# A change to a kernel

A Trainium2 kernel in raw Bass. Each change is traced through the code before it is run; then its result is given, and at the end why.

## The inputs

From the reference program:

~~~python
D_MODEL = 1024
BATCH = 1
SEQ = 1024
DEPTH = 1
GRID_W = 64
CTX_LEN = 256
EPS = 1e-6
DA_HEADS = 4
DA_D = 64
DA_DV = 2 * DA_D
ROPE_AXIS_DIM = DA_D // 2
ROPE_THETA = 10000.0
Q_BLOCK = 128
GDN_HEADS = 4
GDN_DK = 128
GDN_DV = 128
CONV_K = 3
CHUNK = 64
N_EXPERTS = 16
EXPERT_FF = 1024
CAP_FACTOR = 2
DA_QK = DA_HEADS * 2 * DA_D
DA_V = DA_HEADS * DA_DV
GDN_QK = GDN_HEADS * GDN_DK
GDN_V = GDN_HEADS * GDN_DV
GDN_QKV = 2 * GDN_QK + GDN_V
GDN_AB = 2 * 2 * GDN_HEADS
D_MIX = DA_V + GDN_V
IN_SPLIT_POINTS = (DA_QK, 2 * DA_QK, 2 * DA_QK + DA_V, 2 * DA_QK + DA_V + GDN_QKV, 2 * DA_QK + DA_V + GDN_QKV + GDN_V)
IN_COLS = 2 * DA_QK + DA_V + GDN_QKV + GDN_V + GDN_AB
SSM_WIDTH = D_MODEL // 2
SSM_GROUP = 16
SSM_GROUPS = SSM_WIDTH // SSM_GROUP
SSM_STATE = 64
N_HEADS = 8
HEAD_DIM = 64
ATTN_WIDTH = N_HEADS * HEAD_DIM
KV_DIM = HEAD_DIM
IDX_HEADS = 4
IDX_DIM = 64
INDEX_TOPK = 256
N_BRANCH = 2
D_FF = -(-8 * D_MODEL // (3 * 256)) * 256
RMS_EPS = 1e-6
DT_MIN = 1e-3
def setup_inputs(seed=0):
    out = dict(first_inputs(seed))
    for name, value in second_inputs(seed + 1).items():
        if name != "x":
            out[name + "_2"] = value
    return out
def setup_inputs(seed=0):
    import zlib
    import numpy as np
    out = dict(_drawn_inputs(seed))
    spreads = {}
    factors = {'b_mod': 3.756,
     'norm1_g': 3.579,
     'gdn_norm_g': 4.614,
     'lam_q1': 6.201,
     'lam_k1': 2.882,
     'lam_q2': 8.0,
     'lam_k2': 5.76,
     'da_subln_g': 4.333,
     'norm2_g': 4.183,
     'norm1_g_2': 5.786,
     'A_re_2': 64.0,
     'A_im_2': 33.184,
     'log_dt_2': 35.656,
     'B_re_2': 47.48,
     'B_im_2': 47.736,
     'C_re_2': 45.928,
     'C_im_2': 47.12,
     'b_glu_2': 48.995,
     'q_norm_g_2': 8.0,
     'k_norm_g_2': 8.0,
     'idx_k_norm_g_2': 8.0,
     'norm2_g_2': 3.576}
    for name, (base, spread) in spreads.items():
        noise = np.random.default_rng([zlib.crc32(name.encode()), seed]).standard_normal(out[name].shape)
        drawn = base * np.exp(spread * noise) if base else spread * noise
        out[name] = jnp.asarray(drawn.astype(out[name].dtype))
    for name, factor in factors.items():
        out[name] = (out[name] * factor).astype(out[name].dtype)
    return out
~~~

## The kernel

This version passes the check below. Parts that the changes do not touch are left out, as marked.

~~~python
from contextlib import ExitStack
import numpy as np
import concourse.bass as bass
from concourse import mybir
F32 = mybir.dt.float32
U32 = mybir.dt.uint32
I32 = mybir.dt.int32
I32 = mybir.dt.int32
ALU = mybir.AluOpType
ACT = mybir.ActivationFunctionType
AX = mybir.AxisListType.X
P = 128
D = 1024
KD = D // P
L = 1024
LC = 256
LA = LC + L
TC, TL, TA = LC // P, L // P, LA // P
EPS = 1e-6
BIG = 1e30
DAH, DAD, DAV = 4, 64, 128
GH, GD = 4, 128
NE, CAP, FF = 16, 128, 1024
SG, SP, SN = 32, 16, 64
CH = 8
NCH = L // CH
HEADS, HD = 8, 64
# ... lines 28 to 31 left out
def constant_tables():
# ... lines 33 to 41 left out
    axis, within = d // 32, d % 32
    inv = 10000.0 ** (-(2.0 * (within % 16)) / 32.0)
# ... lines 44 to 53 left out
    rope = {"cos": np.cos(ang), "sin": np.sin(ang)}
# ... lines 55 to 61 left out
class Arena:
    def __init__(self, tensor, words):
        self.tensor, self.words, self.used = tensor, words, {}
    def take(self, name, *shape, high=False):
        n = int(np.prod(shape))
        if high:
            at = self.words - n
            for a, b in sorted(self.used.values(), reverse=True):
                if b <= at:
                    break
                at = min(at, a - n)
        else:
            at = 0
            for a, b in sorted(self.used.values()):
                if at + n <= a:
                    break
                at = max(at, b)
        assert at >= 0 and at + n <= self.words, f"{name}: {at + n} of {self.words} words"
        assert name not in self.used, name
        self.used[name] = (at, at + n)
        v = self.tensor[:, at:at + n]
        if len(shape) > 1:
            axes = [f"a{i}" for i in range(len(shape))]
            v = v.rearrange(f"p ({' '.join(axes)}) -> p {' '.join(axes)}", **dict(zip(axes[:-1], shape)))
        return v
    def give(self, *names):
        for name in names:
            del self.used[name]
class Steps:
    def __init__(self, eng, sem, base=0):
        self.eng, self.sem, self.n = eng, sem, base
# ... lines 93 to 98 left out
def broadcast_rows(ap, n=P):
    return ap.partition_broadcast(n)
def row_of(vec):
    return vec.rearrange("(a n) -> a n", a=1)
def stage_entry(e):
    nc, A, ps = e.nc, e.arena, e.ps
    cc = A.take("cc", 2, KD)
    e.silu_c = A.take("silu_c", KD, 2)
    room = A.take("w_ring", 3, KD, 512)
# ... lines 108 to 113 left out
    ss = A.take("ss", TA)
    e.w_da, e.s_wda = A.take("w_da", 2, KD, 512, high=True), [e.keep_sem(f"da_w{i}") for i in range(2)]
    w_mod = e.in_["w_mod"][0].rearrange("(k p) n -> p k n", p=P)
    w_in = e.in_["w_in"][0].rearrange("(k p) n -> p k n", p=P)
    s_c, s_in, s_tab = e.sem("en_c"), e.keep_sem("en_in"), e.sem("en_tab")
    s_w, s_x = [e.sem(f"en_w{i}") for i in range(4)], [e.sem(f"en_x{i}") for i in range(TA)]
    s_silu, s_mm, s_row, s_mt, s_own, s_mod = (e.sem(f"en_{n}") for n in ("silu", "mm", "row", "mt", "own", "mod"))
    s_sq, s_rs, s_rt, s_xn, s_tr, s_eva, s_evd = (e.sem(f"en_{n}") for n in ("sq", "rs", "rt", "xn", "tr", "eva", "evd"))
    NA = 4
    bank = lambda t, half: 4 + (2 * t + half) % 4
    with nc.Block() as block:
# ... lines 125 to 201 left out
        def _(dve):
            step = Steps(dve, s_own)
            def normalise(t):
                if t % 2:
                    dve.wait_ge(s_x[t], 16)
                    step(nc.vector.tensor_tensor_reduce(out=junk2, in0=xa[:, t], in1=xa[:, t], scale=1.0, scalar=0.0, op0=ALU.mult, op1=ALU.add,
                                                        accum_out=ss[:, t:t + 1]))
# ... lines 209 to 221 left out
            dve.wait_ge(s_in, 32)
# ... lines 223 to 227 left out
            nc.vector.tensor_tensor(e.scale1, e.scale1, g1.unsqueeze(2).broadcast_to([P, KD, 2]), ALU.mult).then_inc(s_mod, 1)
# ... lines 229 to 235 left out
def stage_da_project(e):
    nc, A = e.nc, e.arena
    e.qT = A.take("qT", DAH, L)
    e.kT = A.take("kT", DAH, LA)
    e.v = A.take("v", TA, DAH * DAV)
    w, s_w = e.w_da, e.s_wda
    rope = A.take("rope", 2, L)
    raw = A.take("raw", 3, 512)
    tmp = A.take("rope_tmp", 2, 512)
    w_in = e.in_["w_in"][0].rearrange("(k p) n -> p k n", p=P)
    NC = 8
    wm, acc, row = A.take("w_rows", 2, KD, 512), A.take("row_acc", 2, 512), A.take("row_out", 2, 512)
# ... lines 248 to 253 stand in the diff
    for m in range(DAH):
        tasks += [("q", 0, m, s, n) for s, n in TOKEN_RANGES[1:]]
    for m in range(DAH):
        tasks += [("k", 1, m, s, n) for s, n in TOKEN_RANGES]
    tasks += [("v", 2, t, t * P, P) for t in range(TA)]
    first = {c: min(i for i, t in enumerate(tasks) if t[1] == c) for c in range(3)}
    last_of = {c: max(i for i, t in enumerate(tasks) if t[1] == c) for c in range(3)}
    roped = [i for i, t in enumerate(tasks) if t[0] in "qk" and t[3] >= LC]
    s_rope, s_mm, s_raw, s_swap, s_done, s_own = (e.sem(f"dap_{n}") for n in ("rope", "mm", "raw", "swap", "done", "own"))
    with nc.Block() as block:
        @block.sync
# ... lines 265 to 270 stand in the diff
                        sp.wait_ge(s_acc, c - 1)
                    sp.dma_start(wm[:, c % 2], w_mod[:, :, 2 * D + 512 * c:2 * D + 512 * c + 512]).then_inc(s_wm[c % 2], 16)
# ... lines 273 to 275 left out
                if c >= 2:
                    d = c - 2
                    sp.wait_ge(s_rev, d + 1)
                    sp.dma_start(e.rows_dram[d // 2:d // 2 + 1, 512 * (d % 2):512 * (d % 2) + 512], row[0:1, d % 2]).then_inc(e.s_rowst[d % 2], 16)
        @block.tensor
        def _(pe):
            def swap(r):
# ... lines 283 to 285 left out
                nc.tensor.matmul(e.ps[:, 4 + r % 2, :], e.const("swap"), raw[:, r % 3], start=True, stop=True).then_inc(s_swap, 1)
# ... lines 287 to 327 left out
        def _(dve):
            part = Steps(dve, s_part)
            def row_part(r):
                c, half = divmod(r, 2)
# ... lines 332 to 345 left out
            def row_out(c):
                dve.wait_ge(s_rmm, c + 1)
                if c >= 2:
                    dve.wait_ge(e.s_rowst[c % 2], 16 * (c // 2))
# ... lines 350 to 357 left out
            for r, i in enumerate(roped):
                kind, c, m, s, n = tasks[i]
                o = s - LC
                dst = e.qT[:, m, o:o + n] if kind == "q" else e.kT[:, m, s:s + n]
                dve.wait_ge(s_raw, i + 1)
                nc.vector.tensor_tensor(tmp[:, 0], raw[:, r % 3], rope[:, 0, o:o + n], ALU.mult).then_inc(s_own, 1)
                dve.wait_ge(s_swap, r + 1)
                nc.vector.tensor_tensor(tmp[:, 1], e.ps[:, 4 + r % 2, :], rope[:, 1, o:o + n], ALU.mult).then_inc(s_own, 1)
                dve.wait_ge(s_own, 2 * r + 2)
                nc.vector.tensor_tensor(dst, tmp[:, 0], tmp[:, 1], ALU.add).then_inc(s_done, 1)
                row_part(r)
                if r % 2 and r >= 3:
# ... lines 370 to 467 stand in the diff
                nc.scalar.activation(pr[:, i % SLOTS, m], scores(m), ACT.Exp, bias=mx[:, i % SLOTS, m, 1:2], scale=SC,
# ... lines 469 to 498 stand in the diff
            dve.wait_ge(s_lam2, 1)
            step(nc.vector.tensor_tensor(lam[:, 4:5], lam[:, 3:4], lam[:, 2:3], ALU.subtract))
# ... lines 501 to 515 stand in the diff
                step(nc.vector.reciprocal(v[:, 2:4], v[:, 0:2]))
# ... lines 517 to 551 stand in the diff
    e.gqT = A.take("gqT", GH, L)
    e.gkT = A.take("gkT", GH, LA)
    e.gvt = A.take("gvt", TA, GH * GD)
    e.g = A.take("g", TA, 8)
    e.lnb = A.take("lnb", TA, 8)
    e.g_small = A.take("g_small", 6, TA, 8)
    Gs, Ts, Bi, Kd, Eg, EgT = (e.g_small[:, i] for i in range(6))
    grow = A.take("g_rowsb", 2, P)
    e.rows_d, e.s_rows = nc.dram_tensor("gd_rows", (2, TA * 8, P), F32).ap(), e.keep_sem("gp_rows")
    wab = A.take("w_ab", KD, 16)
    vT = A.take("vT", 2, LA)
    w, s_w = e.w_gdn, e.s_wgdn
    xc = A.take("conv_in", 2, LA + 4)
    cw = A.take("conv_w", 3, NB)
    rw = A.take("ab_rows", 2, 8)
    abt = A.take("ab", TA, 16)
    abn = A.take("abn", TA, 16)
    sq = A.take("sq", 2, 512)
    NI = 4
    inv = A.take("inv", NI, 512)
    w_in = e.in_["w_in"][0].rearrange("(k p) n -> p k n", p=P)
    V = lambda b, sh: (xc[:, b, sh:sh + LC], xc[:, b, LC + 2 + sh:LC + 2 + sh + L])
    names = ("in", "taps", "mm", "raw", "conv", "silu", "own", "sq", "ss", "ln", "inv", "nrm", "tr", "tok",
# ... lines 575 to 580 stand in the diff
    raw_of = lambda m: 2 * min(m + 1, GH) + 3 * max(m + 1 - GH, 0)
    NQ = len(qkv)
    norms = [(m, r) for m in range(2 * GH) for r in range(3) if m >= GH or r > 0]
    first = lambda m, r: r == (0 if m >= GH else 1)
    dst_of = lambda m: (e.gqT, e.gkT)[m // GH][:, m % GH] if m < 2 * GH else vT[:, m % 2]
# ... lines 586 to 588 left out
    with nc.Block() as block:
        @block.sync
        def _(sp):
            def small():
                with nc.allow_non_contiguous_dma("vectors by channel"):
                    for i in range(3):
                        sp.dma_start(cw[:, i], e.in_["conv_w"][0, i].rearrange("(m p) -> p m", p=P)).then_inc(s_in, 16)
                sp.dma_start(rw[:, 0], broadcast_rows(e.in_["a_log"][0].rearrange("a b -> (a b)"))).then_inc(s_in, 16)
                sp.dma_start(rw[:, 1], broadcast_rows(e.in_["dt_bias"][0].rearrange("a b -> (a b)"))).then_inc(s_in, 16)
# ... lines 598 to 610 left out
        def _(pe):
# ... lines 612 to 639 left out
                nc.tensor.matmul(e.ps[:, 5, 80:160], e.const("ones"), e.g, start=True, stop=True).then_inc(s_cum, 1)
            def rows():
# ... lines 642 to 649 stand in the diff
                nc.tensor.matmul(e.ps[:, 6 + i % 2, 0:n], e.const("ones"), sq[:, i % 2, 0:n], start=True, stop=True).then_inc(s_ss, 1)
            for i, (m, r) in enumerate(qkv):
# ... lines 652 to 661 left out
                    squares_sum(i - 10)
                if r == 0 and m - 2 >= 2 * GH:
# ... lines 664 to 669 stand in the diff
                    sums()
                elif r == 0 and m == 9:
# ... lines 672 to 675 left out
        def _(act):
# ... lines 677 to 682 left out
            def square(i):
# ... lines 684 to 686 left out
                if i >= 2:
                    act.wait_ge(s_ss, i - 1)
                nc.scalar.activation(sq[:, i % 2, 0:n], dst_of(m)[:, s - base(m):s - base(m) + n], ACT.Square).then_inc(s_sq, 1)
            def root(i):
                n = ranges[norms[i][1]][1]
                act.wait_ge(s_ss, i + 1)
# ... lines 693 to 698 stand in the diff
            for i, (m, r) in enumerate(qkv):
                s, n = ranges[r]
# ... lines 701 to 704 left out
                nc.scalar.activation(xc[:, m % 2, at:at + n], e.ps[:, i % 4, 0:n], ACT.Copy).then_inc(s_raw, 1)
# ... lines 706 to 711 left out
                if r == 2 and m == 5:
                    act.wait_ge(s_abo, 3)
                    nc.scalar.activation(abn, abn, ACT.Exp).then_inc(s_ao, 1)
                    act.wait_ge(s_ao, 2)
                    nc.scalar.activation(abn, abn, ACT.Ln, bias=e.const("ones")[:, 0:1]).then_inc(s_ao, 1)
# ... lines 717 to 726 left out
        def _(dve):
            step, abst = Steps(dve, s_own), Steps(dve, s_abo)
            z, zb = abt[:, :, 0:8], abt[:, :, 8:16]
            def logits_in():
# ... lines 731 to 733 left out
                nc.vector.scalar_tensor_tensor(out=abn, in0=abt, scalar=-1.0, in1=abt, op0=ALU.mult, op1=ALU.min).then_inc(s_abo, 1)
                abst.n += 1
            def decays():
# ... lines 737 to 740 left out
                nc.vector.tensor_tensor(e.lnb, zb, abn[:, :, 8:16], ALU.subtract)
                abst(nc.vector.tensor_tensor(z, z, abn[:, :, 0:8], ALU.add))
                abst(nc.vector.tensor_scalar(rw[:, 0], rw[:, 0], -1.0, None, ALU.mult))
                nc.vector.tensor_tensor(e.g, z, rw[:, 0].unsqueeze(1).broadcast_to([P, TA, 8]), ALU.mult).then_inc(s_g, 1)
            def tables():
                dve.wait_ge(s_cum, 1)
                for d in range(2):
                    abst(nc.vector.tensor_copy(Gs[:, :, 4 * d:4 * d + 4], e.ps[:, 5, 40 * d:40 * d + 40].rearrange("p (a b) -> p a b", b=4)))
                nc.vector.tensor_copy(Ts, e.ps[:, 5, 80:160].rearrange("p (a b) -> p a b", b=8)).then_inc(s_tab, 1)
# ... lines 750 to 757 stand in the diff
                    n = min(4, TA - 4 * g)
                    dve.wait_ge(s_tr, 3 * h + g + 1)
                    nc.vector.tensor_copy(e.gvt[:, 4 * g:4 * g + n, h * GD:(h + 1) * GD],
                                          e.ps[:, turn_bank(3 * h + g), 0:n * P].rearrange("p (a b) -> p a b", b=P)).then_inc(s_tok, 1)
            def normalise(i):
# ... lines 763 to 765 left out
                v = inv[:, i % NI, 0:n]
                step(nc.vector.reciprocal(v, v))
# ... lines 768 to 771 left out
            for m in range(NB):
# ... lines 773 to 778 stand in the diff
                D2 = (d[:, 0:LC], d[:, LC:LA]) if m >= GH else (None, d)
# ... lines 780 to 795 left out
                elif m == 6:
                    decays()
                elif m == 8:
                    tables()
                if m >= 4:
                    for i in range(raw_of(m - 5) if m > 4 else 0, raw_of(m - 4)):
# ... lines 802 to 808 stand in the diff
    GR = A.take("f_rows", 4, GH, P)
# ... lines 810 to 817 left out
    A.give("hT", "w_gdn")
    XTB = A.take("f_xtb", 2, TA - 4, GH, 64, high=True)
    BK.append(A.take("f_bk1", 32, 32, high=True))
# ... lines 821 to 824 left out
    S = A.take("f_state", 2, 2, GH, P)
# ... lines 826 to 829 left out
    groups = ((0, 4), (4, 8), (8, TA))
    rows_d = e.rows_d
    e.gate_dram = nc.dram_tensor("gate_scratch", (GH, P, L), F32).ap()
    blk_d, inv_d, invt_d = (nc.dram_tensor(f"gd_{n}", (3, P, 1024), F32).ap() for n in ("blk", "inv", "invt"))
# ... lines 834 to 849 left out
    turned, kt_tr = e.sem("gd_turned"), both("kttr")
# ... lines 851 to 853 left out
    own, passed, pstep, third = e.sem("gd_own"), e.sem("gd_passed"), e.sem("gd_pstep"), e.sem("gd_third")
# ... lines 855 to 863 left out
    with nc.Block() as block:
        @block.sync
        def _(sp):
# ... lines 867 to 900 left out
            def inverses(g):
# ... lines 902 to 907 left out
                for d in range(2):
                    straight, turn = (inv_d, invt_d) if d == 0 else (invt_d, inv_d)
# ... lines 910 to 1198 left out
        def _(dve):
            TT = nc.vector.tensor_tensor
            step, pst = Steps(dve, own), Steps(dve, pstep)
            def turn(g):
                lo, hi = groups[g]
                if g >= 1:
                    dve.wait_ge(blk_st[g - 1], 128)
                dve.wait_ge(nb, 2 * hi)
                for b in range(4):
                    ins = nc.vector.transpose(TB[q32(b), 0:GH * (hi - lo)].rearrange("p u c -> p (u c)"),
                                              Y[q32(b), 1, lo:hi, :, q32(b)].rearrange("p s h c -> p (s h) c"))
                ins.then_inc(turned, 1)
# ... lines 1211 to 1284 left out
def stage_gdn_out(e):
    nc, A = e.nc, e.arena
# ... lines 1287 to 1293 left out
    sq = A.take("gsq", 2, GH * GD)
    ss = A.take("gss", TL, GH)
    s_in, s_gate, s_sq, s_ss, s_rt, s_own, s_y, s_tr, s_silu, s_ev = (
        e.sem(f"go_{n}") for n in ("in", "gate", "sq", "ss", "rt", "own", "y", "tr", "silu", "ev"))
    h4 = lambda v: v.rearrange("p (h n) -> p h n", h=GH)
# ... lines 1299 to 1356 left out
def stage_out_router(e):
    nc, A, ps = e.nc, e.arena, e.ps
# ... lines 1359 to 1368 left out
    ss = A.take("ss", TL)
    sm = A.take("r_small", 3, TL)
    pr = A.take("r_probs", TL, NE)
# ... lines 1372 to 1374 left out
    s_mm, s_x1, s_x1a, s_sq, s_var, s_rt, s_own, s_h2, s_tr, s_hT, s_lg, s_mx, s_ex, s_pr, s_at, s_gain = (
# ... lines 1376 to 1378 left out
    cat = lambda k: e.catA[:, k] if k < 4 else e.catB[:, k - 4]
    with nc.Block() as block:
# ... lines 1381 to 1402 left out
        def _(pe):
            def turn(t):
                pe.wait_ge(s_h2, t + 1)
                if t:
                    pe.wait_ge(s_hT, t)
                for k in range(KD):
                    ins = nc.tensor.transpose(ps[:, 4 + k // 4, (k % 4) * P:(k % 4 + 1) * P], h2[:, t % 2, k * P:(k + 1) * P], e.ident)
                ins.then_inc(s_tr, 1)
# ... lines 1411 to 1437 left out
        def _(act):
            def squares(t):
                act.wait_ge(s_x1, 2 * (t + 1))
                if t:
                    act.wait_ge(s_sq, t)
                nc.scalar.activation(junk, x1[:, t], ACT.Square, accum_out=ss[:, t:t + 1]).then_inc(s_sq, 1)
# ... lines 1444 to 1446 left out
            def turned(t):
                act.wait_ge(s_tr, t + 1)
                if t >= 2:
                    act.wait_ge(s_lg, t - 1)
                nc.scalar.activation(h2T[:, t % 2], ps[:, 4:6, :].rearrange("p a (b c) -> p (a b) c", c=P), ACT.Copy).then_inc(s_hT, 1)
# ... lines 1452 to 1504 left out
def stage_choose(e):
    nc, A, ps = e.nc, e.arena, e.ps
    e.q_small, e.Bn, e.Cn = A.take("q_small", 40, SG // 2), A.take("Bn", 2, SG // 2, SP), A.take("Cn", 2, 4, P)
    H = 2 * NE
# ... lines 1509 to 1511 left out
    back = A.take("back", 2, CAP)
    both = A.take("both", 4, NE)
    s_max, s_idx, s_rep, s_f, s_tr, s_own = (e.sem(f"ch_{n}") for n in ("max", "idx", "rep", "f", "tr", "own"))
# ... lines 1515 to 1518 left out
    with nc.Block() as block:
# ... lines 1520 to 1553 left out
        def _(pe):
            pe.wait_ge(s_f, 1)
            low, high = e.ident[0:H, 0:NE], e.ident[0:H, NE:H]
# ... lines 1557 to 1561 left out
def stage_experts(e):
    nc, A, ps = e.nc, e.arena, e.ps
# ... lines 1564 to 1579 left out
    J, AR, AI, DT = SG // 2, 0, 1, 2
# ... lines 1581 to 1643 left out
            def turn(rows, signal):
                for k in range(KD):
                    ins = nc.tensor.transpose(ps[:, 6 + k // 4, (k % 4) * P:(k % 4 + 1) * P], rows.rearrange("p (m k) -> p k m", k=KD)[:, k], e.ident)
                ins.then_inc(signal, 1)
# ... lines 1648 to 1710 left out
            def output(i, first):
                dve.wait_ge(s_ht, i + 1)
                if not first:
                    dve.wait_ge(s_d, 2 * i)
                nc.vector.tensor_copy(hT, ps[:, 6:8, :].rearrange("p a (b c) -> p (a b) c", c=P)).then_inc(s_hT, 1)
                if not first:
                    dve.wait_ge(s_y, i)
                nc.vector.tensor_copy(gcol, e.gateT[:, bass.ds(i, 1)]).then_inc(s_gc, 1)
                dve.wait_ge(s_gc, i + 1)
                dve.wait_ge(s_d, 2 * i + 2)
                if not first:
                    dve.wait_ge(s_out, 16 * i)
                nc.vector.scalar_tensor_tensor(out=y, in0=ps[:, 4:6, :].rearrange("p a b -> p (a b)"), scalar=gcol, in1=e.rows[:, 3],
                                               op0=ALU.mult, op1=ALU.mult).then_inc(s_y, 1)
# ... lines 1725 to 1731 left out
    nc, A, ps = e.nc, e.arena, e.ps
# ... lines 1733 to 1738 left out
    ss = A.take("ss", 2, TL)
# ... lines 1740 to 1745 left out
    s_own, s_sq, s_s1, s_var, s_rt, s_n, s_tr, s_ev = (e.sem(f"bt_{n}") for n in ("own", "sq", "s1", "var", "rt", "n", "tr", "ev"))
# ... lines 1747 to 1760 left out
            def squares(t):
                act.wait_ge(s_x[t], 16)
                if t >= 4:
                    act.wait_ge(s_s1, t - 3)
                nc.scalar.activation(x2[:, t % 4], x[:, t], ACT.Square, scale=D ** -0.5, accum_out=ss[:, 0, t:t + 1]).then_inc(s_sq, 1)
# ... lines 1766 to 1768 left out
            def turned(t):
                for j in range(2):
                    act.wait_ge(s_tr, 2 * t + j + 1)
                    nc.scalar.activation(e.hT2[:, 4 * j:4 * j + 4, t * P:(t + 1) * P],
                                         ps[:, (2 * t + j) % 8, :].rearrange("p (a b) -> p a b", b=P), ACT.Copy).then_inc(s_ev, 1)
# ... lines 1774 to 1842 left out
def stage_project2(e):
    nc, A, ps = e.nc, e.arena, e.ps
# ... lines 1845 to 1852 left out
    J = SG // 2
    e.Wr, e.nWi = A.take("Wr", J, (CH + 1), SP), A.take("nWi", J, (CH + 1), SP)
    e.Bc = A.take("Bc", 2, J, SP)
    room = w.rearrange("p a b c -> p (a b c)")
# ... lines 1857 to 1860 left out
    q, Bn, Cn, s_in = e.q_small, e.Bn, e.Cn, e.s_small
# ... lines 1862 to 1865 left out
    G = 15
    gain = A.take("gain", G, HD)
    sq = A.take("sq", 2, G * HD)
# ... lines 1869 to 1871 left out
    ss = A.take("ss", TL, G)
    A.give("V", "Cc", "powers", "ssm_tmp", "ssm_tmp2")
    e.hd = A.take("hd", 8, L)
    s_own, s_act, s_ct, s_c, s_v, s_u, s_uo, s_ang = (e.sem(f"st_{n}") for n in ("own", "act", "ct", "c", "v", "u", "uo", "ang"))
    s_gain, s_sq, s_ss, s_var, s_rt, s_n, s_tr, s_tev = (e.sem(f"hd_{n}") for n in ("in", "sq", "ss", "var", "rt", "n", "tr", "ev"))
# ... lines 1877 to 1952 left out
            def squares(t):
                if t >= 2:
                    act.wait_ge(s_ss, t - 1)
                act.wait_ge(s_ev, TL + t + 1)
                nc.scalar.activation(sq[:, t % 2], r[:, t, 0:G * HD], ACT.Square).then_inc(s_sq, 1)
# ... lines 1958 to 1994 left out
            def exp(out, x):
                n = out.shape[1]
                k, rest, p = (q[:, 30 + 2 * i:30 + 2 * i + n] for i in range(3))
                magic = 12582912.0
                hi = 0.693359375
                lo = float(np.log(2.0) - hi)
                step(TS(rest, x, 88.0, -87.0, ALU.min, ALU.max))
                step(TS(k, rest, float(1 / np.log(2.0)), magic, ALU.mult, ALU.add))
                step(TS(k, k, -magic, None, ALU.add))
                step(STT(out=rest, in0=k, scalar=-hi, in1=rest, op0=ALU.mult, op1=ALU.add))
                step(STT(out=rest, in0=k, scalar=-lo, in1=rest, op0=ALU.mult, op1=ALU.add))
                c = [1.0]
                for i in range(1, 9):
                    c.append(c[-1] / i)
                step(TS(p, rest, c[8], None, ALU.mult))
                for i in range(7, 0, -1):
                    step(STT(out=p, in0=p, scalar=c[i], in1=rest, op0=ALU.add, op1=ALU.mult))
                step(TS(p, p, 1.0, None, ALU.add))
                step(TS(k, k, 127.0, float(2 ** 23), ALU.add, ALU.mult))
                step(nc.vector.tensor_copy(rest.bitcast(I32), k))
                step(TT(out, p, rest, ALU.mult))
# ... lines 2016 to 2118 left out
def stage_ssm(e):
    nc, A, ps = e.nc, e.arena, e.ps
    J = SG // 2
# ... lines 2122 to 2146 left out
    room = e.w_p2.rearrange("p a b c -> p (a b c)")
# ... lines 2148 to 2150 left out
    s_in, s_own, s_rep, s_k, s_ke, s_mz, s_sh, s_v, s_vd, s_S, s_y, s_yo, s_tr, s_tro, s_d, s_a8, s_pown = (
        e.sem(f"ss_{n}") for n in ("in", "own", "rep", "k", "ke", "mz", "sh", "v", "vd", "S", "y", "yo", "tr", "tro", "d", "a8", "pown"))
# ... lines 2153 to 2320 left out
            def scores(lo, hi):
                for n in range(lo, hi):
                    i, c, h = idx_tasks[n]
                    wd = min(512, (i + 1) * P - c)
                    dst = B(i)[:, c:c + wd]
                    wi = e.rv[:, i, HD + h:HD + h + 1]
                    dve.wait_ge(s_rel, n + 1)
                    if h == 0:
                        nc.vector.tensor_scalar(dst, rel[:, n % 2, 0:wd], wi, None, ALU.mult).then_inc(s_acc, 1)
                    else:
                        dve.wait_ge(s_acc, n)
                        nc.vector.scalar_tensor_tensor(out=dst, in0=rel[:, n % 2, 0:wd], scalar=wi, in1=dst, op0=ALU.mult, op1=ALU.add).then_inc(s_acc, 1)
# ... lines 2333 to 2373 left out
        ins = nc.vector.tensor_scalar(junk[j][:, 0:b.shape[-1]], b, cand.bitcast(F32)[:, j:j + 1], 0.0, ALU.is_ge, ALU.add, accum_out=count[:, j:j + 1])
# ... lines 2375 to 2386 left out
        step(nc.vector.scalar_tensor_tensor(out=cand, in0=cand, scalar=1 << (n - 1), in1=drop, op0=ALU.bitwise_xor, op1=ALU.bitwise_xor))
# ... lines 2388 to 2390 left out
    cand, _, count, room, rank, equal = tiles
# ... lines 2392 to 2396 left out
    step(nc.vector.scalar_tensor_tensor(out=equal[:, 0:w], in0=rank[:, 0:w], scalar=room[:, j:j + 1], in1=equal[:, 0:w], op0=ALU.is_le, op1=ALU.mult))
    step(nc.vector.scalar_tensor_tensor(out=b, in0=b, scalar=t, in1=equal[:, 0:w], op0=ALU.is_gt, op1=ALU.add))
def stage_glu(e):
    nc, A, ps = e.nc, e.arena, e.ps
# ... lines 2401 to 2414 left out
    NI = len(idx_tasks) // 2
    s_im, s_rel, s_acc = (e.sem(f"gx_{n}") for n in ("mm", "rel", "acc"))
    s_mm, s_sg, s_y, s_own = (e.sem(f"gl_{n}") for n in ("mm", "sg", "y", "own"))
    steps = [(m, n) for m in range(4) for n in range(2)]
# ... lines 2419 to 2473 left out
            def scores(lo, hi):
                for n in range(lo, hi):
                    i, c, h = idx_tasks[n]
                    wd = min(512, (i + 1) * P - c)
                    dst = B(i)[:, c:c + wd]
                    wi = e.rv[:, i, HD + h:HD + h + 1]
                    dve.wait_ge(s_rel, n + 1)
                    if h == 0:
                        nc.vector.tensor_scalar(dst, rel[:, n % 2, 0:wd], wi, None, ALU.mult).then_inc(s_acc, 1)
                    else:
                        dve.wait_ge(s_acc, n)
                        nc.vector.scalar_tensor_tensor(out=dst, in0=rel[:, n % 2, 0:wd], scalar=wi, in1=dst, op0=ALU.mult, op1=ALU.add).then_inc(s_acc, 1)
# ... lines 2486 to 2504 left out
    nc, A, ps = e.nc, e.arena, e.ps
# ... lines 2506 to 2511 left out
    pr = A.take("pr", 2, L)
    pT = A.take("pT", 2, TL, P)
    sm = A.take("sm", 2, 3, HEADS)
    on = A.take("on", 2, HEADS * HD)
# ... lines 2516 to 2521 left out
    s_own, s_sel, s_bias = (e.sem(f"sp_{n}") for n in ("own", "sel", "bias"))
    s_lg, s_pm, s_ex, s_tr, s_pT, s_pv, s_on, s_ot, s_o = (e.sem(f"sp_{n}") for n in ("lg", "pm", "ex", "tr", "pT", "pv", "on", "ot", "o"))
# ... lines 2524 to 2587 left out
            def output(a, n):
                pe.wait_ge(s_on, a + 1)
                pe.wait_ge(s_pT, n)
                for k in range(4):
                    ins = nc.tensor.transpose(ps[:, 4, k * P:(k + 1) * P], on[:, a % 2, k * P:(k + 1) * P], e.ident)
                ins.then_inc(s_ot, 1)
# ... lines 2594 to 2607 left out
            def turned(n):
                a, i, h = heads[n]
                act.wait_ge(s_tr, n + 1)
                if n >= 2:
                    act.wait_ge(s_pv, n - 1)
                nc.scalar.activation(pT[:, n % 2, 0:i + 1], ps[:, 4:6, :].rearrange("p a (b c) -> p (a b) c", c=P)[:, 0:i + 1], ACT.Copy).then_inc(s_pT, 1)
            def output(a):
                act.wait_ge(s_ot, a + 1)
                i = turns[a]
                nc.scalar.activation(e.yaT[:, :, i * P:(i + 1) * P], ps[:, 4, :].rearrange("p (a b) -> p a b", b=P), ACT.Copy).then_inc(s_o, 1)
# ... lines 2618 to 2676 left out
    nc, A, ps = e.nc, e.arena, e.ps
# ... lines 2678 to 2684 left out
    steps = [(m, n) for m in range(KD) for n in range(2)]
# ... lines 2686 to 2725 left out
    nc, A, ps = e.nc, e.arena, e.ps
# ... lines 2727 to 2735 left out
    ss = A.take("ss", TL)
    s_x = [e.sem(f"o2_xin{i}") for i in range(2)]
    s_g = [e.sem(f"o2_g{i}") for i in range(2)]
    s_mm, s_x3, s_x4, s_sq, s_var, s_rt, s_own, s_h, s_tr, s_ev = (e.sem(f"o2_{n}") for n in ("mm", "x3", "x4", "sq", "var", "rt", "own", "h", "tr", "ev"))
# ... lines 2740 to 2760 left out
            def turn(t):
                pe.wait_ge(s_h, t + 1)
                if t >= 2:
                    pe.wait_ge(s_ev, 2 * (t - 1))
                for k in range(KD):
                    ins = nc.tensor.transpose(ps[:, 4 + 2 * (t % 2) + k // 4, (k % 4) * P:(k % 4 + 1) * P], h[:, t % 2, k * P:(k + 1) * P], e.ident)
                    if k % 4 == 3:
                        ins.then_inc(s_tr, 1)
# ... lines 2769 to 2782 left out
            def squares(t):
                act.wait_ge(s_x4, t + 1)
                if t:
                    act.wait_ge(s_sq, t)
                nc.scalar.activation(junk, e.x4[:, t], ACT.Square, accum_out=ss[:, t:t + 1]).then_inc(s_sq, 1)
# ... lines 2788 to 2790 left out
            def turned(t):
                for j in range(2):
                    act.wait_ge(s_tr, 2 * t + j + 1)
                    nc.scalar.activation(e.hT3[:, 4 * j:4 * j + 4, t * P:(t + 1) * P], ps[:, 4 + 2 * (t % 2) + j, :].rearrange("p (a b) -> p a b", b=P), ACT.Copy).then_inc(s_ev, 1)
# ... lines 2795 to 2828 left out
def stage_ffn_up(e):
    nc, A, ps = e.nc, e.arena, e.ps
# ... lines 2831 to 2839 left out
    half = lambda k0, n0: e.hT3[:, k0:k0 + 4, n0:n0 + 512]
    B11, B12, B21, B22 = half(0, 0), half(0, 512), half(4, 0), half(4, 512)
    room = e.x4.rearrange("p a (b n) -> p (a b) n", n=512)
# ... lines 2843 to 2847 left out
    X, Y, Z, W = (lambda q, i=i: ps[:, 4 * (q % 2) + i, :] for i in range(4))
# ... lines 2849 to 2955 left out
def stage_ffn_down(e):
    nc, A, ps = e.nc, e.arena, e.ps
# ... lines 2958 to 2974 left out
    s_o = [e.keep_sem(f"fd_o{i}") for i in range(4)]
# ... lines 2976 to 2981 left out
    X, Z = 0, 4
# ... lines 2983 to 3111 left out
def build(nc, in_, out):
    e = Env()
    e.nc, e.in_, e.out = nc, in_, out
    with ExitStack() as ctx:
        words = 53100
        tensor = ctx.enter_context(nc.sbuf_tensor("arena", [P, words], F32))
        e.ps = ctx.enter_context(nc.psum_tensor("psum", [P, 8, 512], F32))
        e.arena = Arena(tensor, words)
# ... lines 3120 to 3123 left out
        e.ident = e.const("ident")
# ... lines 3125 to 3127 left out
        e.catA = e.arena.take("catA", 4, L)
        e.hT = e.arena.take("hT", KD, LA)
        e.keep_sem = nc.alloc_semaphore
        e.keep_sem = nc.alloc_semaphore
        for stage in STAGES:
            own = []
            e.sem = lambda name: own.append(nc.alloc_semaphore(name)) or own[-1]
# ... lines 3135 to 3139 left out
    tables, _, rope = constant_tables()
# ... lines 3141 to 3155 left out
~~~

## The check

Each version is built for the chip and then run in the instruction-level simulator with its race detector on. The run must end, and the outputs must be finite and agree with the reference within bounds. A version can fail by a data race, a semaphore race, a deadlock, NaN or inf, wrong values, a read of memory that it has not written, or a refusal by the build. The simulator fills memory that was never written with NaN and refuses most reads of bytes that still belong to an earlier tile.

## Change 1, to the kernel above

~~~diff
--- before.py
+++ after.py
@@ -248,6 +248,7 @@
     w_mod = e.in_["w_mod"][0].rearrange("(k p) n -> p k n", p=P)
     e.rows_dram, e.s_rowst = nc.dram_tensor("mod_rows", (4, D), F32).ap(), [e.keep_sem(f"dap_rowst{i}") for i in range(2)]
     bm = e.catA[0:1]
+    e.lamv, e.sub, e.s_lam = A.take("lamv", 4, DAD, high=True), A.take("subln", 1, high=True), e.keep_sem("da_lamin")
     s_bm = e.sem("dap_bm")
     s_wm, s_acc, s_part, s_rmm, s_rev = [e.sem(f"dap_wm{i}") for i in range(2)], *(e.sem(f"dap_{n}") for n in ("acc", "part", "rmm", "rev"))
     tasks = []
@@ -265,6 +266,10 @@
         def _(sp):
             sp.dma_start(rope, e.in_["rope"].rearrange("p (a n) -> p a n", a=2)).then_inc(s_rope, 16)
             sp.dma_start(bm.rearrange("p a n -> p (a n)"), e.in_["b_mod"][:, 2 * D:6 * D]).then_inc(s_bm, 16)
+            for j, name in enumerate(("lam_q1", "lam_k1", "lam_q2", "lam_k2")):
+                sp.dma_start(e.lamv[:, j], broadcast_rows(e.in_[name][0])).then_inc(e.s_lam, 16)
+            with nc.allow_non_contiguous_dma("a vector by channel"):
+                sp.dma_start(e.sub, e.in_["da_subln_g"][0].rearrange("(p a) -> p a", a=1)).then_inc(e.s_lam, 16)
             for c in range(NC + 2):
                 if c < NC:
                     if c >= 2:
@@ -370,98 +375,92 @@
                     row_out(r // 2 - 1)
                 dve.wait_ge(s_done, r + 1)
             row_out(NC - 1)
-    A.give("w_da", "rope", "raw", "rope_tmp", "w_rows", "row_acc", "row_out", "silu_c")
+    A.give("w_da", "rope", "raw", "rope_tmp", "w_rows", "row_acc", "silu_c")
 def stage_da(e):
     nc, A, ps = e.nc, e.arena, e.ps
     SLOTS = 3
     e.w_gdn, e.s_wgdn = A.take("w_gdn", 2, KD, 256, high=True), [e.keep_sem(f"gp_w{i}") for i in range(2)]
+    e.o_da, e.ss_da = A.take("o", TL, DAH * DAV), A.take("ss", TL, DAH)
     pr = A.take("probs", SLOTS, 2, LA)
     aT = A.take("aT", 2, TA, P)
-    o = A.take("o", TL, DAH * DAV)
+    o, ss, lamv, sub = e.o_da, e.ss_da, e.lamv, e.sub
     mx = A.take("mx", SLOTS, 2, 2)
     sm = A.take("sm", SLOTS + 1, 4)
-    lamv = A.take("lamv", 4, DAD)
     lam = A.take("lam", 8)
-    sub = A.take("subln", 1)
-    sq = A.take("sq", 2, DAH * DAV)
-    ss = A.take("ss", TL, DAH)
+    sq = A.take("sq", 2, DAV)
     steps = [(t, h) for t in range(TL) for h in range(DAH)]
     N = len(steps)
-    COLS = ((0, 512), (512, 512), (1024, 256))
+    CHUNKS = ((0, 1024, 256), (0, 0, 512), (1, 0, 512), (0, 512, 512), (1, 512, 512), (1, 1024, 256))
     GROUPS = [range(g, min(g + 4, TA)) for g in range(0, TA, 4)]
-    s_in, s_own, s_lam, s_lam2, s_comb, s_tr, s_aT, s_pv, s_o = (
-        e.sem(f"da_{n}") for n in ("in", "own", "lam", "lam2", "comb", "tr", "aT", "pv", "o"))
+    s_own, s_lam, s_lam2, s_comb, s_tr, s_aT, s_aT0, s_pv, s_o, s_sq = (
+        e.sem(f"da_{n}") for n in ("own", "lam", "lam2", "comb", "tr", "aT", "aT0", "pv", "o", "sq"))
     s_qk, s_mx, s_exp = ([e.sem(f"da_{n}{m}") for m in range(2)] for n in ("qk", "mx", "exp"))
-    s_sq, s_ss, s_rt, s_on, s_oT, s_cat = (e.sem(f"da_{n}") for n in ("sq", "ss", "rt", "on", "oT", "cat"))
     SC = DAD ** -0.5
-    h4 = lambda v: v.rearrange("p (h n) -> p h n", h=DAH)
-    scores = lambda m: ps[:, 3 * m:3 * m + 3, :].rearrange("p a b -> p (a b)")[:, 0:LA]
+    room = ps.rearrange("p a b -> p (a b)")
+    scores = lambda m: room[:, 1536 * m:1536 * m + LA]
+    summed = ps[:, 7, 0:P]
+    back = lambda i, g: (aT[:, i % 2, 4 * g:4 * g + len(GROUPS[g]), :], ps[:, 6, 0:len(GROUPS[g]) * P].rearrange("p (a b) -> p a b", b=P))
     with nc.Block() as block:
         @block.sync
         def _(sp):
-            for j, name in enumerate(("lam_q1", "lam_k1", "lam_q2", "lam_k2")):
-                sp.dma_start(lamv[:, j], broadcast_rows(e.in_[name][0])).then_inc(s_in, 16)
-            with nc.allow_non_contiguous_dma("a vector by channel"):
-                sp.dma_start(sub, e.in_["da_subln_g"][0].rearrange("(p a) -> p a", a=1)).then_inc(s_in, 16)
+            for i in range(2):
+                sp.wait_ge(e.s_rowst[i], 64)
             w_in = e.in_["w_in"][0].rearrange("(k p) n -> p k n", p=P)
             for c in range(2):
                 at = 3 * DAH * DAV + 256 * c
                 sp.dma_start(e.w_gdn[:, c], w_in[:, :, at:at + 256]).then_inc(e.s_wgdn[c], 16)
         @block.tensor
         def _(pe):
-            def qk(i, m):
-                if i >= N:
-                    return
+            def scored(i, part):
                 t, h = steps[i]
-                if i:
-                    pe.wait_ge(s_exp[m], i)
-                for j, (c, n) in enumerate(COLS):
-                    ins = nc.tensor.matmul(ps[:, 3 * m + j, 0:n], e.qT[64 * m:64 * m + 64, h, t * P:(t + 1) * P],
-                                           e.kT[64 * m:64 * m + 64, h, c:c + n], start=True, stop=True)
-                ins.then_inc(s_qk[m], 1)
+                for j in part:
+                    m, c, n = CHUNKS[j]
+                    if i and j in (0, 2):
+                        pe.wait_ge(s_exp[m], i)
+                    half = slice(64 * m, 64 * m + 64)
+                    ins = nc.tensor.matmul(scores(m)[:, c:c + n], e.qT[half, h, t * P:(t + 1) * P], e.kT[half, h, c:c + n], start=True, stop=True)
+                    if j == 3:
+                        ins.then_inc(s_qk[0], 1)
+                    elif j == 5:
+                        ins.then_inc(s_qk[1], 1)
             def turn(i, g):
-                if 3 * i + g:
-                    pe.wait_ge(s_aT, 3 * i + g)
+                if g == 0:
+                    pe.wait_ge(s_comb, i + 1)
+                    if i:
+                        pe.wait_ge(s_aT, 2 * i)
+                elif g == 1:
+                    pe.wait_ge(s_aT0, i + 1)
+                else:
+                    pe.wait_ge(s_aT, 2 * i + 1)
                 for j in GROUPS[g]:
                     ins = nc.tensor.transpose(ps[:, 6, (j % 4) * P:(j % 4 + 1) * P], pr[:, i % SLOTS, 0, j * P:(j + 1) * P], e.ident)
                 ins.then_inc(s_tr, 1)
-            def weigh(i, g):
+            def weigh(i):
                 t, h = steps[i]
-                pe.wait_ge(s_aT, 3 * i + g + 1)
-                if g == 0 and i:
+                if i:
                     pe.wait_ge(s_o, i)
-                for j in GROUPS[g]:
-                    ins = nc.tensor.matmul(ps[:, 7, 0:P], aT[:, i % 2, j, :], e.v[:, j, h * P:(h + 1) * P],
-                                           start=(j == 0), stop=(j == TA - 1))
-                if g == 2:
-                    ins.then_inc(s_pv, 1)
-            for i in range(2):
-                for m in range(2):
-                    qk(i, m)
-            for i in range(N):
-                pe.wait_ge(s_comb, i + 1)
-                turn(i, 0)
-                qk(i + 2, 0)
-                turn(i, 1)
-                weigh(i, 0)
-                qk(i + 2, 1)
-                turn(i, 2)
-                weigh(i, 1)
-                weigh(i, 2)
-            for t in range(TL):
-                pe.wait_ge(s_on, t + 1)
-                if t >= 4:
-                    pe.wait_ge(s_cat, t - 3)
-                for h in range(DAH):
-                    ins = nc.tensor.transpose(ps[:, t % 4, h * P:(h + 1) * P], o[:, t, h * P:(h + 1) * P], e.ident)
-                ins.then_inc(s_oT, 1)
+                for j in range(TA):
+                    if j == 8:
+                        pe.wait_ge(s_aT, 2 * i + 2)
+                    ins = nc.tensor.matmul(summed, aT[:, i % 2, j, :], e.v[:, j, h * P:(h + 1) * P], start=(j == 0), stop=(j == TA - 1))
+                ins.then_inc(s_pv, 1)
+            for i in range(N + 2):
+                if i >= 2:
+                    turn(i - 2, 0)
+                if i < N:
+                    scored(i, range(1))
+                if i >= 2:
+                    turn(i - 2, 1)
+                if i < N:
+                    scored(i, range(1, 6))
+                if i >= 2:
+                    turn(i - 2, 2)
+                    weigh(i - 2)
         @block.scalar
         def _(act):
             act.wait_ge(s_lam, 2)
             nc.scalar.activation(lam[:, 2:4], lam[:, 0:2], ACT.Exp).then_inc(s_lam2, 1)
             def exp(i, m):
-                if i >= N:
-                    return
                 act.wait_ge(s_mx[m], i + 1)
                 if i >= SLOTS and m == 0:
                     act.wait_ge(s_tr, 3 * (i - SLOTS) + 3)
@@ -469,30 +468,30 @@
                                      accum_out=sm[:, i % (SLOTS + 1), m:m + 1]).then_inc(s_exp[m], 1)
             def copy(i, g):
                 act.wait_ge(s_tr, 3 * i + g + 1)
-                if g == 0 and i >= 2:
+                if i >= 2:
                     act.wait_ge(s_pv, i - 1)
-                n = len(GROUPS[g])
-                nc.scalar.activation(aT[:, i % 2, 4 * g:4 * g + n, :], ps[:, 6, 0:n * P].rearrange("p (a b) -> p a b", b=P), ACT.Copy).then_inc(s_aT, 1)
-            exp(0, 0)
-            exp(0, 1)
-            exp(1, 0)
-            for i in range(N):
-                copy(i, 0)
-                exp(i + 1, 1)
-                copy(i, 1)
-                exp(i + 2, 0)
-                copy(i, 2)
-            for t in range(TL):
-                act.wait_ge(s_o, DAH * (t + 1))
-                if t >= 2:
-                    act.wait_ge(s_ss, t - 1)
-                nc.scalar.activation(sq[:, t % 2], o[:, t], ACT.Square).then_inc(s_sq, 1)
-            act.wait_ge(s_ss, TL + 1)
-            nc.scalar.activation(ss, ss, ACT.Sqrt).then_inc(s_rt, 1)
+                nc.scalar.activation(*back(i, g), ACT.Copy).then_inc(s_aT, 1)
+            def squares(i):
+                t, h = steps[i]
+                act.wait_ge(s_o, i + 1)
+                if i >= 2:
+                    act.wait_ge(s_sq, i - 1)
+                nc.scalar.activation(sq[:, i % 2], o[:, t, h * P:(h + 1) * P], ACT.Square, accum_out=ss[:, t, h:h + 1]).then_inc(s_sq, 1)
+            for i in range(N + 2):
+                if i >= 2:
+                    copy(i - 2, 1)
+                if i >= 3:
+                    squares(i - 3)
+                if i >= 2:
+                    copy(i - 2, 2)
+                if i < N:
+                    exp(i, 0)
+                    exp(i, 1)
+            squares(N - 1)
         @block.vector
         def _(dve):
             step = Steps(dve, s_own)
-            dve.wait_ge(s_in, 80)
+            dve.wait_ge(e.s_lam, 80)
             for j in range(2):
                 step(nc.vector.tensor_tensor(lamv[:, 2 * j], lamv[:, 2 * j], lamv[:, 2 * j + 1], ALU.mult))
                 nc.vector.tensor_reduce(lam[:, j:j + 1], lamv[:, 2 * j], AX, ALU.add).then_inc(s_lam, 1)
@@ -501,15 +500,11 @@
             step(nc.vector.tensor_scalar(lam[:, 4:5], lam[:, 4:5], -0.2, None, ALU.add))
             step(nc.vector.tensor_scalar(sub, sub, 0.8, None, ALU.mult))
             def maximum(i, m):
-                if i >= N:
-                    return
                 v = mx[:, i % SLOTS, m]
                 dve.wait_ge(s_qk[m], i + 1)
                 step(nc.vector.tensor_reduce(v[:, 0:1], scores(m), AX, ALU.max))
                 nc.vector.tensor_scalar(v[:, 1:2], v[:, 0:1], -SC, None, ALU.mult).then_inc(s_mx[m], 1)
             def combine(i):
-                if i >= N:
-                    return
                 v = sm[:, i % (SLOTS + 1)]
                 dve.wait_ge(s_exp[0], i + 1)
                 dve.wait_ge(s_exp[1], i + 1)
@@ -517,35 +512,26 @@
                 step(nc.vector.tensor_scalar(v[:, 3:4], v[:, 3:4], lam[:, 4:5], v[:, 0:1], ALU.mult, ALU.mult))
                 nc.vector.scalar_tensor_tensor(out=pr[:, i % SLOTS, 0], in0=pr[:, i % SLOTS, 1], scalar=v[:, 3:4],
                                                in1=pr[:, i % SLOTS, 0], op0=ALU.mult, op1=ALU.add).then_inc(s_comb, 1)
+            def copy(i):
+                dve.wait_ge(s_tr, 3 * i + 1)
+                if i >= 2:
+                    dve.wait_ge(s_pv, i - 1)
+                nc.vector.tensor_copy(*back(i, 0)).then_inc(s_aT0, 1)
             def output(i):
                 t, h = steps[i]
                 dve.wait_ge(s_pv, i + 1)
-                nc.vector.tensor_scalar(o[:, t, h * P:(h + 1) * P], ps[:, 7, 0:P], sm[:, i % (SLOTS + 1), 2:3], None, ALU.mult).then_inc(s_o, 1)
-            for i in range(2):
-                for m in range(2):
-                    maximum(i, m)
-                    if i == 0 and m == 1:
-                        combine(0)
-            for i in range(N):
-                if i:
-                    output(i - 1)
-                combine(i + 1)
-                maximum(i + 2, 0)
-                maximum(i + 2, 1)
-            output(N - 1)
-            for t in range(TL):
-                dve.wait_ge(s_sq, t + 1)
-                nc.vector.tensor_reduce(ss[:, t], h4(sq[:, t % 2]), AX, ALU.add).then_inc(s_ss, 1)
-            dve.wait_ge(s_ss, TL)
-            step(nc.vector.tensor_scalar(ss, ss, 1.0 / DAV, EPS, ALU.mult, ALU.add))
-            nc.vector.reciprocal(ss, ss).then_inc(s_ss, 1)
-            dve.wait_ge(s_rt, 1)
-            for t in range(TL):
-                nc.vector.tensor_tensor(h4(o[:, t]), h4(o[:, t]), ss[:, t].unsqueeze(2).broadcast_to([P, DAH, DAV]), ALU.mult).then_inc(s_on, 1)
-            for t in range(TL):
-                dve.wait_ge(s_oT, t + 1)
-                nc.vector.tensor_scalar(e.catA[:, :, t * P:(t + 1) * P], h4(ps[:, t % 4, :]), sub[:, 0:1], None, ALU.mult).then_inc(s_cat, 1)
-    A.give("probs", "aT", "o", "mx", "sm", "lamv", "lam", "subln", "sq", "ss", "qT", "kT", "v")
+                nc.vector.tensor_scalar(o[:, t, h * P:(h + 1) * P], summed, sm[:, i % (SLOTS + 1), 2:3], None, ALU.mult).then_inc(s_o, 1)
+            for i in range(N + 2):
+                if 1 <= i <= N:
+                    combine(i - 1)
+                if i < N:
+                    maximum(i, 0)
+                    maximum(i, 1)
+                if 1 <= i <= N:
+                    copy(i - 1)
+                if i >= 2:
+                    output(i - 2)
+    A.give("probs", "aT", "mx", "sm", "lamv", "lam", "sq", "qT", "kT", "v", "row_out")
 def stage_gdn_project(e):
     nc, A = e.nc, e.arena
     NB = 3 * GH
@@ -575,6 +561,10 @@
              "ab", "abw", "abown", "abact", "g", "cum", "tab", "tabexp", "grows", "gtr", "pad")
     s_in, s_taps, s_mm, s_raw, s_conv, s_silu, s_own, s_sq, s_ss, s_ln, s_inv, s_nrm, s_tr, s_tok, s_ab, s_abw, s_abo, s_ao, s_g, s_cum, s_tab, s_tx, s_grows, s_gtr, s_pad = (
         e.sem(f"gp_{n}") for n in names)
+    s_var, s_rt, s_on, s_oT, s_cat = (e.sem(f"dt_{n}") for n in ("var", "rt", "on", "oT", "cat"))
+    o, ss, sub = e.o_da, e.ss_da, e.sub
+    h4 = lambda v: v.rearrange("p (h n) -> p h n", h=DAH)
+    o_bank = lambda t: e.ps[:, 5 + 2 * (t % 2), :]
     chunks = [(1536 + 256 * c, 256) for c in range(8)]
     ranges = TOKEN_RANGES
     qkv = [(m, r) for m in range(NB) for r in range(3) if m >= GH or r > 0]
@@ -642,8 +632,17 @@
                 pe.wait_ge(s_tx, 1)
                 nc.tensor.transpose(e.ps[0:80, 4, 0:P], Gs.rearrange("p a b -> p (a b)"), e.ident)
                 nc.tensor.transpose(e.ps[0:80, 4, P:2 * P], EgT.rearrange("p a b -> p (a b)"), e.ident).then_inc(s_gtr, 1)
+            def attention_turned(t):
+                pe.wait_ge(s_on, t + 1)
+                if t >= 2:
+                    pe.wait_ge(s_cat, t - 1)
+                for h in range(DAH):
+                    ins = nc.tensor.transpose(o_bank(t)[:, h * P:(h + 1) * P], o[:, t, h * P:(h + 1) * P], e.ident)
+                ins.then_inc(s_oT, 1)
             def squares_sum(i):
                 s, n = ranges[norms[i][1]]
+                if i == 0:
+                    pe.wait_ge(s_cat, TL)
                 pe.wait_ge(s_sq, i + 1)
                 if i >= 2:
                     pe.wait_ge(s_ln, i - 1)
@@ -664,6 +663,8 @@
                     v_tokens(m - 2, 0, 2)
                 elif r == 2 and m - 2 >= 2 * GH:
                     v_tokens(m - 2, 2, 3)
+                if 1 <= i <= TL:
+                    attention_turned(i - 1)
                 if 1 <= i <= TA:
                     logits(i - 1)
                 elif r == 2 and m == 7:
@@ -693,6 +694,8 @@
                 if i >= NI:
                     act.wait_ge(s_nrm, i - NI + 1)
                 nc.scalar.activation(inv[:, i % NI, 0:n], e.ps[:, 6 + i % 2, 0:n], ACT.Sqrt, bias=e.eps[:, 0:1]).then_inc(s_ln, 1)
+            act.wait_ge(s_var, 1)
+            nc.scalar.activation(ss, ss, ACT.Sqrt).then_inc(s_rt, 1)
             act.wait_ge(s_in, 80)
             nc.scalar.activation(rw[:, 0], rw[:, 0], ACT.Exp).then_inc(s_ao, 1)
             act.wait_ge(s_pad, 1)
@@ -750,8 +753,16 @@
                 abst(nc.vector.tensor_tensor(Bi, e.lnb, Gs, ALU.subtract))
                 dve.wait_ge(s_tab, 1)
                 nc.vector.tensor_tensor(Kd, Ts, Bi, ALU.add).then_inc(s_tab, 1)
+            step(nc.vector.tensor_scalar(ss, ss, 1.0 / DAV, EPS, ALU.mult, ALU.add))
+            nc.vector.reciprocal(ss, ss).then_inc(s_var, 1)
             nc.vector.memset(xc, 0.0).then_inc(s_pad, 1)
+            dve.wait_ge(s_rt, 1)
+            for t in range(TL):
+                nc.vector.tensor_tensor(h4(o[:, t]), h4(o[:, t]), ss[:, t].unsqueeze(2).broadcast_to([P, DAH, DAV]), ALU.mult).then_inc(s_on, 1)
             dve.wait_ge(s_in, 80)
+            def attention_out(t):
+                dve.wait_ge(s_oT, t + 1)
+                nc.vector.tensor_scalar(e.catA[:, :, t * P:(t + 1) * P], h4(o_bank(t)), sub[:, 0:1], None, ALU.mult).then_inc(s_cat, 1)
             def v_out(m):
                 h = m - 2 * GH
                 for g in range(3):
@@ -773,6 +784,8 @@
                 if m - 2 >= 2 * GH:
                     v_out(m - 2)
                 dve.wait_ge(s_raw, raw_of(m))
+                for t in range(max(2 * m - 1, 0), min(2 * m + 1, TL)):
+                    attention_out(t)
                 d = dst_of(m)
                 if m >= 2 * GH + 2:
                     dve.wait_ge(s_tr, 3 * (m - 2 * GH - 1))
@@ -802,7 +815,7 @@
                         normalise(i)
             v_out(NB - 2)
             v_out(NB - 1)
-    A.give("vT", "conv_in", "conv_w", "ab_rows", "ab", "abn", "sq", "inv", "w_ab", "g_rowsb", "g", "lnb")
+    A.give("vT", "conv_in", "conv_w", "ab_rows", "ab", "abn", "sq", "inv", "w_ab", "g_rowsb", "g", "lnb", "o", "ss", "subln")
 def stage_gdn(e):
     nc, A, ps = e.nc, e.arena, e.ps
     Y = A.take("f_Y", 2, TA, GH, P)
~~~

### Trace

1. Hunks in order.
 - da_project: takes `lamv` (256 words) and `subln` (1) high, plus kept semaphore `da_lamin`; five DMAs are added on SP; `row_out` is no longer given.
 - stage_da: `o` and `ss` become `e.o_da`, `e.ss_da`; `sq` shrinks to [2,128]; scores stay in banks 0-5, turns in bank 6, sums in bank 7; new semaphores are `s_aT0` and a per-step `s_sq`; the loops of PE, ACT and DVE are rewritten; the tail (normalise, transpose, `catA`) goes away.
 - gdn_project: the tail reappears with `dt_*` semaphores, `o_bank` 5 and 7, `attention_turned`, `attention_out`, a `s_cat` wait in `squares_sum`, and a wider give list.

2. New names and who writes them. `lamv` and `sub` receive 5 DMAs at +16, and `dve.wait_ge(e.s_lam, 80)` needs the full sum, so a partial completion cannot satisfy it. The kept `da_lamin` differs from the local `da_lam`. `sub` is scaled by 0.8 in stage_da and read in the next block. `o` and `ss` are written in stage_da and read one Block later, as `qT` is.

3. Does `row_out` end while a store still reads it? Stores run for d = 0..7, four per parity, so 64 each. SP waits `e.s_rowst[i], 64` before the block ends, and the give follows. The value is reachable: closed.

4. Scores. The chunk order is m0 at 1024, m0 at 0, m1 at 0, m0 at 512, m1 at 512, m1 at 1024. m0's last is j=3 and m1's last is j=5; both carry the increment. The Trainium skill's tensor engine page states that matmuls complete in program order, so `s_qk[0]` covers j=0, 1 and 3. The first write of each map waits `s_exp[m], i` at j=0 and j=2, meaning exp(i-1,m) has read it. Offsets 1536m+c are bank starts and no chunk exceeds 512 columns. The 64-row halves write different banks, so no two row tiles share one.

5. Bank 6. Can a turn overwrite an uncopied group? At i=5: turn(5,0) waits `s_comb` 6 and `s_aT` 10 (both ACT copies of steps 0..4); DVE copies group 0 after `s_tr` 16 and raises `s_aT0` to 6; turn(5,1) waits for that; ACT copies after `s_tr` 17, giving `s_aT` 11; turn(5,2) waits 11; ACT copies after 18, giving 12. Readers and the writer strictly alternate, and DVE and ACT never read together.

6. `weigh(5)`: tiles 0..7 need groups 0 and 1, already observed by PE through turn(5,1) and turn(5,2); tile 8 waits `s_aT` 12. Bank 7 waits `s_o` 5, meaning output(4) is done. Reuse of `aT[i % 2]`: both copies wait `s_pv, i - 1`, so weigh(i-2) has ended. Reads of `aT` are ordered.

7. Slots. exp(i,0) waits `s_tr` 3(i-3)+3, which follows `s_comb` i-2, so `pr[i % 3]` and the sums in `sm[i % 4]` are consumed; m=1 follows on ACT. `sm` column 2 of step i-4 is read by output(i-4) in DVE trip i-2, before combine(i) in trip i+1. `mx` slot: maximum(i) waits `s_qk`, behind `s_exp` i. `sq[i % 2]` waits `s_sq, i - 1`, and each accumulator goes to its own `ss[:, t, h]`.

8. Do the three loops lock? DVE trip i: combine(i-1), maximum(i), copy(i-1), output(i-2). copy(i-1) needs turn(i-1,0), which is PE trip i+1. To arrive there PE finishes trip i: turn(i-2,1) needs copy(i-2) (DVE trip i-1), scored(i) needs exp(i-1) (ACT trip i-1), turn(i-2,2) needs ACT copy(i-2,1) (ACT trip i), and weigh(i-2) needs output(i-3) (DVE trip i-1). None needs DVE past combine(i-1). ACT trip i has squares(i-3), needing output(i-3), DVE trip i-1, which follows copy(i-2), itself needing only turn(i-2,0) at the head of PE trip i. No cycle.
 First trips: DVE trip 0 is maximum(0); trip 1 waits `s_tr` 1 from PE trip 2, which needs `s_comb` 1, already issued. Last: N=32, DVE trip 33 is output(31), PE trip 33 is weigh(31), and ACT ends with squares(31). Counts finish.

9. The moved tail, start. DVE scales `ss` (stepped), takes the reciprocal with `s_var`, memsets `xc`, waits `s_rt`. ACT waits `s_var`, roots, then waits `s_in` and `s_pad`. `s_pad` is raised before DVE waits `s_rt`, so no lock. The eight multiplications raise `s_on` to 8, and PE waits `s_on, t + 1`.

10. The moved tail, loop. attention_turned(t) comes in PE trip i=t+1. DVE does out 0 at m=0, 1-2 at m=1, 3-4 at m=2, 5-6 at m=3, 7 at m=4, behind `s_raw` 2, 4, 6, 8, 11. Turned(4) at i=5 needs `s_cat` 3, i.e. out(2) at m=1, which needs turned(2) at i=3 and raw 4 (trip 3). Turned(7) at i=8 needs 6, i.e. out(5) at m=3, raw 8 (trip 7). Satisfied.
 The tight one: squares_sum(0) waits `s_cat` 8, so out(7), so raw 11, the copy of task 10. `squares_sum(i - 10)` first runs in PE trip 10. If task 10's matmuls precede it in the omitted lines, which its place late in the trip suggests, PE has already issued them. ACT must copy task 10 without needing `s_ss`: only square(2) and later wait on it. A lag of 8 tasks or more on ACT puts square(2) after that copy; the lag is in omitted lines. This stays a possibility, not a finding.

11. Banks of the tail: transposes alternate 5 and 7, and trip t waits `s_cat` t-1, so out(t-2) has left the bank. Bank 7's next user, squares_sum(1), comes after the `s_cat` 8 wait; bank 5's printed user `sums` comes at m=7 or later, behind it too. QKV uses `i % 4`, banks 0-3. `logits` runs in the same trips and its bank is left out.

12. Space. Constants are not printed, so no total is formed. In shape: `o` lands where `rope` lay, above qT, kT and v; gqT, gkT and gvt (4096+5120+5120) fill exactly the 14336 words freed below it. `lamv` goes under `w_da`. `o`, `ss` and `sq` do not collide by name with the takes shown in gdn_project. `stage_gdn` starts with `o` given, though `g_small` has shifted up, leaving a gap; most of its later takes are omitted.

13. Operand legality: VectorE `tensor_copy` and `tensor_scalar` read one PSUM tensor each and write SBUF; the transposes are fp32 into PSUM. `catA` is written later than before, and the router reads it afterwards; `bm`, which aliases it, is read in da_project's block only.

14. Weighing. Every printed wait is both sufficient and reachable. The riskiest new access is the write of `sq`'s sums into bank 7 against `attention_out`'s reads of the attention transposes, closed by `pe.wait_ge(s_cat, TL)`; its cost is the dependence of step 10, which could only become a deadlock through omitted order. Arena placement is the other residual. A pass is the forecast.

Verdict before the run: it passes the check (chance of passing: 80 in 100).

### Result

The version passed the check. It also gave the right result on a Trainium2 chip.

## Why change 1 passed

A near version failed with a data race:

~~~text
RaceCondition: Single-core race (core 0)
WRITE(arena) without proper synchronization with prior op READ(arena) that updates dap_rowst1 to 64, but this WRITE only waited on dap_rowst1 >= 48. The prior op is SDMA packets on HWDGE queue of SP (qSPDynamicHW) engines 0 (#42 on engine 0).
Prior Instruction I-556 :  SP DMACopy wait:S[dap_rev]>=8 out=[dt.float32@mod_rows_set+3584:[[512, 1], [1, 512]]] in=[dt.float32@arena_set+44097:[[53100, 1], [1, 512]]] queue=qSPDynamicHW mode=Copy oob_is_err=True cce_op=AluOpType.bypass single_packet=False ant_dge_precooked=True  update:S[dap_rowst1]+=16
[cut]
~~~

From that version to this one (the hunks that bear on the fault; 5 others are left out):

~~~diff
--- before.py
+++ after.py
@@ -376,5 +376,5 @@
                 dve.wait_ge(s_done, r + 1)
             row_out(NC - 1)
-    A.give("w_da", "rope", "raw", "rope_tmp", "w_rows", "row_acc", "row_out", "silu_c")
+    A.give("w_da", "rope", "raw", "rope_tmp", "w_rows", "row_acc", "silu_c")
 def stage_da(e):
     nc, A, ps = e.nc, e.arena, e.ps
@@ -393,16 +393,17 @@
     CHUNKS = ((0, 1024, 256), (0, 0, 512), (1, 0, 512), (0, 512, 512), (1, 512, 512), (1, 1024, 256))
     GROUPS = [range(g, min(g + 4, TA)) for g in range(0, TA, 4)]
-    s_own, s_lam, s_lam2, s_comb, s_tr, s_aT, s_pv, s_o, s_sq = (
-        e.sem(f"da_{n}") for n in ("own", "lam", "lam2", "comb", "tr", "aT", "pv", "o", "sq"))
+    s_own, s_lam, s_lam2, s_comb, s_tr, s_aT, s_aT0, s_pv, s_o, s_sq = (
+        e.sem(f"da_{n}") for n in ("own", "lam", "lam2", "comb", "tr", "aT", "aT0", "pv", "o", "sq"))
     s_qk, s_mx, s_exp = ([e.sem(f"da_{n}{m}") for m in range(2)] for n in ("qk", "mx", "exp"))
     SC = DAD ** -0.5
     room = ps.rearrange("p a b -> p (a b)")
     scores = lambda m: room[:, 1536 * m:1536 * m + LA]
-    groups = (ps[:, 6, :], ps[:, 7, :], ps[:, 5, 256:512])
-    turned = lambda j: groups[j // 4][:, (j % 4) * P:(j % 4 + 1) * P]
-    summed = ps[:, 2, 256:256 + P]
+    summed = ps[:, 7, 0:P]
+    back = lambda i, g: (aT[:, i % 2, 4 * g:4 * g + len(GROUPS[g]), :], ps[:, 6, 0:len(GROUPS[g]) * P].rearrange("p (a b) -> p a b", b=P))
     with nc.Block() as block:
         @block.sync
         def _(sp):
+            for i in range(2):
+                sp.wait_ge(e.s_rowst[i], 64)
             w_in = e.in_["w_in"][0].rearrange("(k p) n -> p k n", p=P)
             for c in range(2):
@@ -512,7 +528,9 @@
                     maximum(i, 0)
                     maximum(i, 1)
+                if 1 <= i <= N:
+                    copy(i - 1)
                 if i >= 2:
                     output(i - 2)
-    A.give("probs", "aT", "mx", "sm", "lamv", "lam", "sq", "qT", "kT", "v")
+    A.give("probs", "aT", "mx", "sm", "lamv", "lam", "sq", "qT", "kT", "v", "row_out")
 def stage_gdn_project(e):
     nc, A = e.nc, e.arena
~~~

It could most easily break at `row_out`. SP's last two stores read it, and nothing in `stage_da_project` waits for them: `row_out(7)` on DVE waits only 16 * (7 // 2) = 48.

The near version's I-556 stores at `mod_rows` +3584 = 3*1024 + 512. That is d = 7, `row[0:1, 1]`, the fourth store on `dap_rowst1`, raising it to 64. The near version gave `row_out` before `stage_da`, so its tiles could lie there, and a write that had waited only for 48 raced with the store's read. The printed part of the message does not name the writer; likely a `stage_da` tile such as `mx` or `lam`.

Here the give moves to the end of `stage_da`, after SP's `sp.wait_ge(e.s_rowst[i], 64)`, so no tile of that stage occupies the bytes. Later reuse follows the end of a block in which SP saw all four stores per parity.

The early give also stands in the first kernel. There the lam loads followed the stores on SP, and DVE waited `s_in, 80` for them. By the DMA page a later descriptor's completion on the same queue of an engine means earlier ones have finished reading. That likely protected it; moving the loads ahead of the stores removed it.

The rule: a compute engine's write over bytes that a store issued from SP or ACT reads needs a wait for the store's full count, or for a later DMA of the same queue whose completion on the same engine shows that the read has finished.

The trace in hindsight. The forecast was right. Step 3 decided it: d = 0..7 gives four stores per parity, 4 * 16 = 64, and the give follows that wait. It did not ask why the former give had been safe.

One step is false in part. Step 10 says that only square(2) and later wait on `s_ss`, but `root(i)` has `act.wait_ge(s_ss, i + 1)`, so root(0) too must follow the copy of task 10 on ACT; where it is called is left out. The counts of steps 5, 6 and 10 recompute. Steps 10, 11 and 12 leaned on left-out lines: the lag on ACT, the bank of `logits`, and the placement (`o` where `rope` lay). The pass settles for the simulator the doubts over the `s_cat` 8 wait and the arena space; the chip run gave the right result.

To carry over. When DMA loads move ahead of stores on one queue, or a staging tile's release moves, check that a wait for the last store's full count stands before any new tile can use those bytes; a producer's own reuse wait covers only the earlier stores.
